# A change to a kernel

A Trainium2 kernel in Tile. Each change is traced through the code before it is run; then its result is given, and at the end why.

## The inputs

From the reference program:

~~~python
D_MODEL = 1024
BATCH = 1
SEQ = 1024
DEPTH = 2
EPS = 1e-6
ROPE_THETA = 10000.0
MASK_VALUE = -1e30
DN_HEADS = 4
DN_DK = 128
DN_DV = 128
DN_CONV = 4
DN_CHUNK = 64
SC_CHANNELS = 512
SC_CONV = 3
HG_HEADS = 4
HG_DK = 128
HG_DV = 128
HG_CHUNK = 64
SWA_PATTERNS = ((128, 1), (512, 4), (2048, 16))
SWA_HEADS = 4
SWA_DH = 128
FFN_HIDDEN = -(-8 * D_MODEL // (3 * 256)) * 256
DN_W = DN_HEADS * DN_DK
DN_VW = DN_HEADS * DN_DV
AB_SPLITS = (2 * DN_W + DN_VW, DN_VW, DN_HEADS, DN_HEADS, SC_CHANNELS, SC_CHANNELS, SC_CHANNELS)
AB_IN = sum(AB_SPLITS)
AB_OUT = DN_VW + SC_CHANNELS
HG_W = HG_HEADS * HG_DK
HG_VW = HG_HEADS * HG_DV
SWA_W = len(SWA_PATTERNS) * SWA_HEADS * SWA_DH
CD_SPLITS = (HG_W, HG_W, HG_VW, HG_VW, SWA_W, SWA_W, SWA_W)
CD_IN = sum(CD_SPLITS)
CD_OUT = HG_VW + SWA_HEADS * SWA_DH
N_EVEN = (DEPTH + 1) // 2
N_ODD = DEPTH // 2
kernel_name = 'hybrid_deltanet_shortconv_hgrn2_dilated_swa'
_drawn_inputs = setup_inputs
def setup_inputs(seed: int = 0) -> dict:
    key = jax.random.key(seed)
    keys = iter(jax.random.split(key, 24))
    f32 = jnp.float32
    def dense(shape, fan_in):
        return jax.random.normal(next(keys), shape, f32) * (fan_in ** -0.5)
    def gain(shape):
        return 1.0 + 0.02 * jax.random.normal(next(keys), shape, f32)
    x = jax.random.normal(next(keys), (BATCH, SEQ, D_MODEL), f32)
    norm_mix_g = gain((DEPTH, D_MODEL))
    norm_ffn_g = gain((DEPTH, D_MODEL))
    norm_final_g = gain((D_MODEL,))
    ab_w_in = dense((N_EVEN, D_MODEL, AB_IN), D_MODEL)
    dn_conv_w = dense((N_EVEN, DN_CONV, 2 * DN_W + DN_VW), DN_CONV)
    dn_a_log = jnp.log(jax.random.uniform(next(keys), (N_EVEN, DN_HEADS), f32, 1.0, 16.0))
    dt = jnp.exp(jax.random.uniform(next(keys), (N_EVEN, DN_HEADS), f32, math.log(1e-3), math.log(1e-1)))
    dn_dt_bias = dt + jnp.log(-jnp.expm1(-dt))
    dn_norm_g = gain((N_EVEN, DN_DV))
    sc_conv_w = dense((N_EVEN, SC_CONV, SC_CHANNELS), SC_CONV)
    ab_w_out = dense((N_EVEN, AB_OUT, D_MODEL), AB_OUT)
    cd_w_in = dense((N_ODD, D_MODEL, CD_IN), D_MODEL)
    hg_lower_bounds = 0.1 * jax.random.normal(next(keys), (N_ODD, HG_W), f32)
    hg_norm_g = gain((N_ODD, HG_DV))
    cd_w_out = dense((N_ODD, CD_OUT, D_MODEL), CD_OUT)
    ffn_w_gate = dense((DEPTH, D_MODEL, FFN_HIDDEN), D_MODEL)
    ffn_w_up = dense((DEPTH, D_MODEL, FFN_HIDDEN), D_MODEL)
    ffn_w_down = dense((DEPTH, FFN_HIDDEN, D_MODEL), FFN_HIDDEN)
    return {'x': x, 'norm_mix_g': norm_mix_g, 'norm_ffn_g': norm_ffn_g, 'norm_final_g': norm_final_g,
            'ab_w_in': ab_w_in, 'dn_conv_w': dn_conv_w, 'dn_a_log': dn_a_log, 'dn_dt_bias': dn_dt_bias,
            'dn_norm_g': dn_norm_g, 'sc_conv_w': sc_conv_w, 'ab_w_out': ab_w_out,
            'cd_w_in': cd_w_in, 'hg_lower_bounds': hg_lower_bounds, 'hg_norm_g': hg_norm_g,
            'cd_w_out': cd_w_out, 'ffn_w_gate': ffn_w_gate, 'ffn_w_up': ffn_w_up, 'ffn_w_down': ffn_w_down}
def setup_inputs(seed=0):
    import zlib
    import numpy as np
    out = dict(_drawn_inputs(seed))
    spreads = {}
    factors = {'norm_ffn_g': 3.262, 'norm_final_g': 2.998, 'dn_norm_g': 7.178, 'hg_norm_g': 8.0}
    for name, (base, spread) in spreads.items():
        noise = np.random.default_rng([zlib.crc32(name.encode()), seed]).standard_normal(out[name].shape)
        drawn = base * np.exp(spread * noise) if base else spread * noise
        out[name] = jnp.asarray(drawn.astype(out[name].dtype))
    for name, factor in factors.items():
        out[name] = (out[name] * factor).astype(out[name].dtype)
    return out
~~~

## The kernel

This version passes the check below. Parts that the changes do not touch are left out, as marked.

~~~python
from contextlib import ExitStack
import numpy as np
import concourse.bass as bass
import concourse.tile as tile
from concourse import mybir
from concourse._compat import with_exitstack
F32 = mybir.dt.float32
F32R = mybir.dt.float32r
I32 = mybir.dt.int32
AF = mybir.ActivationFunctionType
ALU = mybir.AluOpType
PSUM = bass.MemoryType.PSUM
DRAM = bass.MemoryType.DRAM
MULT, ADD, SUB, MAX, MIN = ALU.mult, ALU.add, ALU.subtract, ALU.max, ALU.min
P = 128
T_LEN = 1024
DM = 1024
KT = DM // P
NH = 2
HT = 512
ALL = slice(0, HT)
EPS = 1e-6
# ... lines 23 to 28 stand in the diff
LV_SMALL = (1, 2, 4, 8, 16)
CX = 3 * P + P + 96
def weight_chunks():
    n = [("ab", j) for j in range(16)] + [("abg", j) for j in range(12)] + [("abo", j) for j in range(8)]
    n += [("cd", j) for j in range(52)] + [("cdo", j) for j in range(8)]
    for layer in range(2):
        n += [("g", layer, f) for f in range(NF)] + [("u", layer, f) for f in range(NF)]
# ... lines 36 to 42 stand in the diff
    def pool(name, side="left", space=None):
        kw = {} if space is None else {"space": space}
        if space is None:
            kw["side"] = side
        if space is not DRAM:
            kw["reuse_waits"] = "tile"
        return tc.tile_pool(name=name, bufs=1, **kw)
    hnp = ctx.enter_context(pool("hnp"))
    ring = ctx.enter_context(pool("ring", side="right"))
    const = ctx.enter_context(pool("const", side="right"))
    ps = ctx.enter_context(pool("ps", space=PSUM))
    dr = ctx.enter_context(pool("dr", space=DRAM))
# ... lines 55 to 63 left out
    V.memset(onesn, 1.0 / DM)
# ... lines 65 to 67 left out
    def psg():
        return ps.tile([P, HT], F32, tag="g", name="psg", bufs=2)
    def psu():
        return ps.tile([P, HT], F32, tag="u", name="psu", bufs=3)
    def psm():
        return ps.tile([P, HT], F32, tag="m", name="psm", bufs=3)
    def split(hi, lo, src, eng=V):
        S.copy(hi, src)
        eng.tensor_tensor(lo, src, hi.bitcast(F32), op=SUB)
    def unit():
        return ring.tile([P, 2, DM], F32R, tag="w", name="w", bufs=4)
    def wload(*names):
        us = []
        for n in names:
            us.append(unit())
            raw = ring.tile([P, DM], F32, tag="raw", name="raw", bufs=2)
            dma(raw, w_all[W_AT[n]])
            split(us[-1][:, 0, :], us[-1][:, 1, :], raw)
        return us
    def wk(w, i):
        return tuple(w[i][:, z, :].rearrange("p (k c) -> p k c", k=KT) for z in range(2))
    def mm3(o, terms, first=True, last=True, **kw):
        n = len(terms)
        for i, (lh, ll, rh, rl) in enumerate(terms):
            T.matmul(o, lh, rh, start=first and i == 0, stop=False, **kw)
            T.matmul(o, lh, rl, start=False, stop=False, **kw)
            T.matmul(o, ll, rh, start=False, stop=last and i == n - 1, **kw)
    def hk(hn, z, k):
        return hn[k // KH][z][:, k % KH, :]
    def proj(w, hn, order=range(KT), o=None, first=True, last=True):
        o = psu() if o is None else o
        mm3(o, [(w[0][:, k, :], w[1][:, k, :], hk(hn, 0, k), hk(hn, 1, k)) for k in order], first, last)
        return o
    def quarter(pool_=None, name="hn"):
        p, n = (hnp, 8) if pool_ is None else (pool_, 6)
        return tuple(p.tile([P, KH, HT], F32R, tag="hn", name=name + "hl"[z], bufs=n) for z in range(2))
    hd = [[dr.tile([P, KT, HT], F32, name=f"hd{j}{i}") for i in range(NH)] for j in range(3)]
    cat = [[dr.tile([KT, P, HT], F32, name=f"cat{i}{j}") for j in range(NH)] for i in range(2)]
    class Trunk:
        def __init__(self, es):
            self.hp = es.enter_context(pool("trunk", side="right"))
            self.short = es.enter_context(ExitStack())
            self.p = self.short.enter_context(pool("tmp", side="right"))
            self.h = {}
            self.acc, self.sq = {}, {}
        def tmp(self, tag, shape=(HT,), bufs=1, dt=F32):
            return self.p.tile([P] + list(shape), dt, tag=tag, name=tag, bufs=bufs)
        def begin(self, half, src, ds=range(KT)):
            self.h[half] = [self.hp.tile([P, KH, HT], F32, tag=f"h{half}{i}", name=f"h{half}{i}", bufs=1)
                            for i in range(2)]
            self.load(half, src, ds)
        def load(self, half, src, ds):
            for d in ds:
# ... lines 121 to 137 stand in the diff
        def rms(self, half, cols=ALL, between=lambda: None):
            a = self.acc[half][:, cols]
            q = self.sq.pop(half)
            if cols.stop == HT:
                del self.acc[half]
            n = (cols.stop - cols.start) // P
            st = psm()
            for i, x in enumerate((a, q)):
                for j in range(n):
                    T.matmul(st[:, j:j + 1], x[:, j * P:(j + 1) * P], onesn, start=i + j == 0, stop=i == 1,
                             skip_group_check=True)
            v = self.tmp("v4", (4,), 2)[:, 0:n]
            V.tensor_scalar(v, st[:, 0:n], EPS, None, op0=ADD)
            r = self.tmp("r4", (4,), 2)[:, 0:n]
            G.tensor_tensor(r, v, mhalf[:, 0:n], op=ALU.pow)
            between()
            return r
        def spread(self, r):
            n = r.shape[1]
            pb = psm()[:, 0:n * P]
            for j in range(n):
                T.matmul(pb[:, j * P:(j + 1) * P], r[:, j:j + 1].to_broadcast([P, P]), ident, start=True, stop=True)
            return pb
        def save(self, half, d, dst):
            dma(dst[:, d, :], self.at(half, d))
        def scale(self, half, row, pb, ks=range(KT)):
            for k in ks:
                h = self.at(half, k)
                V.scalar_tensor_tensor(h, h, vec[:, row + k:row + k + 1], pb, op0=MULT, op1=MULT)
        def norm(self, half, row, dg=None):
            pb = self.spread(self.rms(half) if dg is None else dg)
            hn = [quarter(), quarter()]
            for k in range(KT):
                self.scale(half, row, pb, (k,))
                split(hk(hn, 0, k), hk(hn, 1, k), self.at(half, k))
            return hn
    def splits(q, src, ks=((0, 2), (2, 4)), eng=V):
        for a, b in ks:
            split(q[0][:, a:b, :], q[1][:, a:b, :], src[:, a:b, :], eng)
    def norm_first(tr, row, dg):
        pb = tr.spread(dg)
        b11, b21 = quarter(), quarter()
        for i, q in enumerate((b11, b21)):
            for k in (0, 2):
                tr.scale(0, row, pb, range(i * KH + k, i * KH + k + 2))
                splits(q, tr.h[0][i], ((k, k + 2),))
        return b11, b21
    class Up:
# ... lines 186 to 191 stand in the diff
            self.loads = 0
        def raw(self, kind, f, spare=False):
            t = self.left.tile([P, DM], F32, tag="spare", name="raw", bufs=1) if spare else \
                ring.tile([P, DM], F32, tag="raw", name="raw", bufs=2)
            dma(t, w_all[W_AT[kind, self.layer, f]])
            return t
        def take(self):
            self.n += 1
            i = self.n - 9
            return self.right.tile([P, 2, DM], F32R, tag=f"w{i % 6}", name="w", bufs=1) if i >= 0 and i % 6 < 2 else unit()
        def part(self, f, src, left, right, later=None, u=None):
            u = u or self.take()
            c = slice(0 if left else HT, DM)
            if later:
                S.copy(u[:, 0, c], src[:, c])
                later(lambda: V.tensor_tensor(u[:, 1, c], src[:, c], u[:, 0, c].bitcast(F32), op=SUB))
            else:
                split(u[:, 0, c], u[:, 1, c], src[:, c])
            self.named(f, u, left, right)
        def named(self, f, u, left, right):
            v = u.rearrange("p z (k c) -> p z k c", k=KT)
            for i, n in enumerate((left, right)):
                if n:
                    self.units[f][n] = tuple(v[:, z, i * KH:(i + 1) * KH] for z in range(2))
        def sums(self, a, b):
            s = self.left.tile([P, DM], F32, tag="s", name="ws", bufs=1)
            G.tensor_tensor(s[:, HT:], b[:, :HT], b[:, HT:], op=ADD)
            G.tensor_tensor(s[:, :HT], s[:, HT:], a[:, :HT], op=SUB)
            return s
        def part_a(self, f, a):
            self.part(f, a, "a11", "a12")
        def part_b(self, f, s):
            self.part(f, s, "s2", "s1")
        def part_c(self, f, a, b):
            G.tensor_tensor(b[:, :HT], a[:, :HT], b[:, :HT], op=SUB)
            self.part(f, b, "s3", "a22")
        def part_d(self, f, a, s):
            G.tensor_tensor(a[:, HT:], a[:, HT:], s[:, :HT], op=SUB)
            self.part(f, a, None, "s4")
        def weights(self, f):
            self.loads += 2
            a, b = self.raw("g", f, self.loads % 3 == 2), self.raw("u", f, self.loads % 3 == 0)
            self.part_a(f, a)
            s = self.sums(a, b)
            self.part_b(f, s)
            self.part_c(f, a, b)
            self.part_d(f, a, s)
        def prod(self, o, f, name, b, first=True, last=True):
            w = self.units[f][name]
            mm3(o, [(w[0][:, k, :], w[1][:, k, :], b[0][:, k, :], b[1][:, k, :]) for k in range(KH)], first, last,
                skip_group_check=True)
        def p1(self, f, b):
            self.x[f] = psu()
            self.prod(self.x[f], f, "a11", b)
        def p2(self, f, b, y):
            self.y[f] = y
            self.prod(y, f, "a12", b)
        def snap(self, f):
            g = self.g1[f] = self.gate()
            S.copy(g, self.x[f])
            return g
        def add11(self, f, g):
            V.tensor_tensor(g, g, self.y.pop(f), op=ADD)
# ... lines 255 to 268 stand in the diff
            S.copy(s, self.x[f])
        def p7(self, f, t3):
            self.prod(self.x[f], f, "s3", t3, first=False)
            c = self.c22[f] = self.kept(f >= 3, "c22")
            S.copy(c, self.x[f])
            V.tensor_tensor(c, c, self.z[f], op=ADD)
        def hidden(self):
            return self.right.tile([P, HT], F32, tag="hid", name="hid", bufs=4)
        def end(self, f, t4, b22):
            x, z = self.x.pop(f), self.z.pop(f)
            self.prod(x, f, "a22", t4, first=False)
# ... lines 280 to 285 stand in the diff
            V.tensor_tensor(h, self.u2.pop(f), z, op=ADD)
# ... lines 287 to 292 stand in the diff
            return todo[0]
        def run(self, tr, row, b11, b21, hx, close, left, right):
            E = mybir.EngineType
            with tc.manual_schedule(engines={E.PE, E.DVE, E.Activation, E.Pool}):
                b22, t3, t4 = self.turn(tr, row, b11, b21, hx, close, left, right)
            t1, t2 = self.t12
            self.weights(3)
            self.p7(2, t3)
            for f in range(3, NF):
                if f > 3:
                    self.weights(f)
# ... lines 304 to 316 stand in the diff
            xa = hx.tile([P, 2, DM], F32, tag="hn", name="xa", bufs=6)
            xu = hx.tile([P, 2, DM], F32R, tag="hn", name="xu", bufs=6)
            for i, kind in enumerate("gu"):
                dma(xa[:, i, :], w_all[W_AT[kind, self.layer, 1]])
            ga, sa = xa[:, 0, :], xa[:, 1, :]
            w2 = self.raw("g", 2, True)
            u0, g0 = (ring.tile([P, DM], F32, tag="raw", name="raw", bufs=2) for _ in range(2))
            dma(g0, w_all[W_AT["g", self.layer, 0]])
            dma(u0, w_all[W_AT["u", self.layer, 0]])
            V.tensor_tensor(sa[:, HT:], sa[:, :HT], sa[:, HT:], op=ADD)
            sub(V, sa[:, :HT], sa[:, HT:], ga[:, :HT])
            split(xu[:, 0, :], xu[:, 1, :], sa)
# ... lines 329 to 337 left out
            dg = tr.rms(1, between=low)
            self.p2(0, b21, psg())
            pb = tr.spread(dg)
            self.p1(1, b11)
            self.p2(1, b21, psg())
            self.p1(2, b11)
            self.p2(2, b21, psm())
            tr.short.close()
            self.snaps = left("snaps")
            (a0, b0), (a1, b1) = tr.h[0], tr.h[1]
            lo, hi = slice(0, 2), slice(2, 4)
            t1, b22 = quarter(name="t1"), quarter(name="b22")
            t2, t3, t4 = quarter(hx, "t2"), quarter(hx, "t3"), quarter(hx, "t4")
            self.t12 = t1, t2
            def comb(t, dst, x, y, between=lambda: None):
                for c in (lo, hi):
                    sub(V, dst[:, c, :], x[:, c, :], y[:, c, :])
                    high(t, dst, (c,))
                    if c is lo:
                        between()
            def high(t, src, cs=(lo, hi)):
                for c in cs:
                    S.copy(t[0][:, c, :], src[:, c, :])
            def rest(t, src):
                for c in (lo, hi):
                    sub(V, t[1][:, c, :], src[:, c, :], t[0][:, c, :].bitcast(F32))
# ... lines 364 to 371 left out
            u1 = self.raw("u", 1)
            tr.scale(1, row, pb, range(KH, KT))
            low = self.prepared(0, g0, None, "s4")
            low()
            u2 = self.raw("u", 2)
            sub(G, u1[:, :HT], ga[:, :HT], u1[:, :HT])
            rest(t1, a0)
            self.p5(0, t1, psm())
            self.p5(1, t1, psm())
            g.append(self.snap(1))
            comb(t2, a0, b1, a0)
            rest(t2, a0)
            self.add11(0, g[0])
            g.append(self.snap(2))
            high(b22, b1)
            V.tensor_tensor(sa[:, HT:], u2[:, :HT], u2[:, HT:], op=ADD)
# ... lines 388 to 392 left out
            comb(t3, a1, b1, a1, low)
            self.p6(1, t2)
            rest(t3, a1)
            self.p5(2, t1, psg())
            low = self.prepared(1, u1, "s3", "a22")
            comb(t4, b0, b0, a0, low)
            self.p6(2, t2)
            rest(t4, b0)
            rest(b22, b1)
            close()
            self.right = right("up")
            us = [self.take()]
            self.first = [self.hidden()]
            self.p7(0, t3)
            us.append(self.take())
            self.right.tile([P, 32], F32, name="pad")
            self.p7(1, t3)
            self.add11(1, g[1])
            self.gate11(0)
            self.gate11(1)
            low = self.prepared(1, s, None, "s4", us[0])
            low()
            low = self.prepared(2, u2, "s3", "a22", us[1])
            low()
            self.add11(2, g[2])
            self.part(2, w2, None, "s4")
            self.end(0, t4, b22)
            self.gate11(2)
# ... lines 421 to 489 stand in the diff
            if k // KH not in qs:
                qs[k // KH] = quarter()
            f = hp.tile([P, HT], F32, tag="m", name="cin", bufs=4 - layer)
            dma(f, cat_d[k])
            split(hk(qs, 0, k), hk(qs, 1, k), f)
        tr.begin(half, src)
        for d0 in range(0, KT, 2):
            w = wload((name, d0), (name, d0 + 1))
            for i in range(2):
                o = proj(wk(w, i), qs, order, psg() if i else psu())
                h = tr.at(half, d0 + i)
                V.tensor_tensor(h, h, o, op=ADD)
                tr.piece(half, d0 + i)
                tr.save(half, d0 + i, hd[2 * layer][half])
                yield
    def mixer_ab(hn, rb, hp, tr, first, second, close):
        scr_n = dr.tile([4, 32, 32, 32], F32, name="scr_n")
        scr_y = dr.tile([4, 32, 32, 32], F32, name="scr_y")
        scr_c = dr.tile([8, P, 4, CX], F32, name="scr_c")
        scr_d = dr.tile([4, 8, P], F32, name="scr_d")
        scr_z = dr.tile([NH, P, 4, HT], F32, name="scr_z")
        catd = cat[0]
        front = ExitStack()
        fp = front.enter_context(pool("front"))
        masks = fp.tile([P, 2, P], F32, name="masks")
        dma(masks.rearrange("p a b -> p (a b)"), c_f[:, C_TRI:C_RM])
# ... lines 516 to 518 left out
        wqk, wvz = first
        def lead(o, half, carry=None):
# ... lines 521 to 528 left out
        os3 = [proj(wk(wqk, 0), hn[0]), proj(wk(wqk, 1), hn[0])]
        r = tr.rms(0)
        os3.append(proj(wk(wvz, 0), hn[0], range(KH), last=False))
        pb = tr.spread(r)
        proj(wk(wvz, 0), hn[0], range(KH, KT), os3[2], first=False)
        second(0)
        S.copy(rb[0], pb)
        for which, o in enumerate(os3):
            early[0, which] = lead(o, 0)
        early[0, 3] = proj(wk(wvz, 1), hn[0])
# ... lines 539 to 545 left out
        with ExitStack() as es:
# ... lines 547 to 552 left out
            raw = fp.tile([P, KT, 8], F32, name="wba_raw")
# ... lines 554 to 557 left out
            def scalars():
                with ExitStack() as e2:
# ... lines 560 to 574 left out
                    t1, t2, t3, t4 = (bp.tile([P, 8, 4], F32, name=f"bt{i}") for i in range(4))
# ... lines 576 to 624 left out
            def short_conv(tick):
# ... lines 626 to 630 left out
                for hh in range(2):
                    wb = wload(("abg", 2 * hh), ("abg", 2 * hh + 1))
                    for i in range(2):
# ... lines 634 to 637 left out
                        for half in range(NH):
# ... lines 639 to 646 left out
                            for j in range(3):
                                src = cs[:, half * HT + j:half * HT + j + HT]
# ... lines 649 to 654 left out
                            ob = halves(wk(wb, i), half)
# ... lines 656 to 661 left out
            if True:
                ap_ = ea.enter_context(pool("apool", side="right"))
                def at(tag, shape=(HT,), bufs=2, p=ap_):
                    return p.tile([P] + list(shape), F32, tag=tag, name=tag, bufs=bufs)
                def conv_silu(h, which, w, half, carry, d):
# ... lines 667 to 673 left out
                    for j in range(4):
                        src = xp[:, j:j + HT]
# ... lines 676 to 741 left out
                def step(u, i):
                    k = plan.get(u, "AxBx")[i]
                    if k == "S":
                        next(sc_, None)
                    elif k in waiting and waiting[k]:
                        g = waiting[k].pop(0)
                        next(g, None)
                        if k == "A":
                            waiting["B"].append(g)
                for u in range(8):
# ... lines 752 to 766 left out
                    waiting["A"].append(chunk_mats(h, half, kk, v))
            def inverses():
# ... lines 769 to 783 left out
                with ExitStack() as e2:
# ... lines 785 to 813 left out
                    for i in range(2):
                        yts.append(xp_.tile([P, 4, P], F32, name=f"yt{i}"))
                        G.memset(yts[i], 0.0)
                        x64s.append(xp_.tile([64, 4, 64], F32, name=f"x64{i}"))
# ... lines 818 to 822 left out
            def delta(yd, xd, load_al, load_cx):
# ... lines 824 to 910 left out
                            V.scalar_tensor_tensor(sn[:, h, :], sp_[:, h, :], sca["gt"][:, c, h:h + 1],
                                                   p2[:, h * P:(h + 1) * P], op0=MULT, op1=ADD)
# ... lines 913 to 949 left out
                def levels(*fs):
                    fs = [(f, c) for f, c in fs if 0 <= c < 8]
# ... lines 952 to 989 left out
    def mixer_cd(hn, hp, second, close):
# ... lines 991 to 995 left out
        with ExitStack() as es:
# ... lines 997 to 1015 left out
            raw = vec[:, R_LB:R_LB + 4]
# ... lines 1017 to 1051 left out
            def hgrn(h, half, states):
# ... lines 1053 to 1079 left out
                def blocks(od, a, x):
# ... lines 1081 to 1144 left out
                last = half == NH - 1
# ... lines 1146 to 1188 left out
            def hgrn_gates():
                ws = [wload(("cd", 12 + 2 * i), ("cd", 13 + 2 * i)) for i in range(2)]
# ... lines 1191 to 1205 left out
            def swa_v(p, tick):
                w = wload(*(("cd", 40 + p * 4 + i) for i in range(4)))
                v = [u.rearrange("p z (k e) -> p z k e", k=2) for u in w]
                def part(o, tt, ks):
                    t = slice(tt % 4 * P, tt % 4 * P + P)
                    mm3(o, [(hk(hn[tt // 4], 0, k)[:, t], hk(hn[tt // 4], 1, k)[:, t], v[k // 2][:, 0, k % 2],
                             v[k // 2][:, 1, k % 2]) for k in ks], ks[0] == 0, ks[-1] == KT - 1)
# ... lines 1213 to 1258 left out
            class Attend:
# ... lines 1260 to 1264 left out
                def blocks(self, n):
# ... lines 1266 to 1319 left out
            def combine(h, g, ol, sums):
                t, st = [ol], [sums]
                for p in range(2):
                    a = tl(f"cm{p}", (4, 132))
                    dma(a[:, :, 0:P + 2],
                        scr_o[h, p, g * HT:(g + 1) * HT].rearrange("(j i) d -> i j d", i=P)[:, :, 0:P + 2])
                    t.append(a)
                    st.append(a[:, :, P:P + 2])
                yield
                mx, dn, w3, tmp = tl("mx", (4,)), tl("dn", (4,)), tl("w3", (3, 4)), tl("tmp4", (4,))
                V.tensor_tensor(mx, st[0][:, :, 0], st[1][:, :, 0], op=MIN)
                V.tensor_tensor(mx, mx, st[2][:, :, 0], op=MIN)
                for p in range(3):
                    V.tensor_tensor(w3[:, p, :], st[p][:, :, 0], mx, op=SUB)
                S.activation(w3, w3, AF.Exp, scale=-1.0)
                for p in range(3):
                    d = dn if p == 0 else tmp
                    V.tensor_tensor(d, w3[:, p, :], st[p][:, :, 1], op=MULT)
                    if p:
                        V.tensor_tensor(dn, dn, tmp, op=ADD)
                V.reciprocal(tmp, dn)
                for p in range(3):
                    V.tensor_tensor(w3[:, p, :], w3[:, p, :], tmp, op=MULT)
                    V.tensor_tensor(t[p][:, :, 0:P], t[p][:, :, 0:P],
                                    w3[:, p, :, None].to_broadcast([P, 4, P]), op=MULT)
                    if p:
                        V.tensor_tensor(t[0][:, :, 0:P], t[0][:, :, 0:P], t[p][:, :, 0:P], op=ADD)
                yield
                yield
                o = psu()
                for j in range(4):
                    T.transpose(o[:, j * P:(j + 1) * P], t[0][:, j, 0:P], ident)
                go = tl("sw", bufs=2)
                S.copy(go, o)
                dma(catd[g][4 + h], go)
# ... lines 1355 to 1426 left out
    tr = Trunk(es)
# ... lines 1428 to 1431 left out
    hn = [[quarter(), quarter()] for _ in range(NH)]
# ... lines 1433 to 1437 left out
        V.scalar_tensor_tensor(lo, x, g, hi.bitcast(F32), op0=MULT, op1=SUB)
    def second(step, r=[]):
# ... lines 1440 to 1448 left out
    def coming(name):
        u, raw = unit(), ring.tile([P, DM], F32, tag="raw", name="raw", bufs=2)
# ... lines 1451 to 1467 left out
    first = [[arrived(*w0)], []]
# ... lines 1469 to 1482 left out
    squares(0, range(5, KT))
    residual = x_t
    def finish(half, dg):
        pb = tr.spread(dg)
        for k in range(KT):
            tr.scale(half, R_FIN, pb, (k,))
            if k % 2:
                dma(out[half, k - 1:k + 1].rearrange("k p t -> p k t"), tr.h[half][k // KH][:, k % KH - 1:k % KH + 1, :])
    def gain(half, d, cols=ALL):
        h = tr.at(half, d)[:, cols]
        S.activation(h, h, AF.Copy, scale=vec[:, R_FIN + d:R_FIN + d + 1])
    def scaled(half, cols, pb):
        for a, b in ((0, 4), (4, 6), (6, 8)):
            h = tr.h[half][a // KH][:, a % KH:a % KH + b - a, cols]
            V.tensor_tensor(h, h, pb[:, None, :].to_broadcast([P, b - a, pb.shape[1]]), op=MULT)
            dma(out[half, a:b, :, cols].rearrange("k p t -> p k t"), h)
    for layer in range(2):
        if layer == 0:
            mixer_ab(hn, rb, hp, tr, first, second, es.close)
        else:
            dg1 = tr.rms(1)
            mes = ExitStack()
            hp = mes.enter_context(pool("mix"))
            mixer_cd(hn, hp, lambda: hn.append(tr.norm(1, R_MIX + KT, dg1)), es.close)
        es = ExitStack()
        tr = Trunk(es)
        row = R_FFN + layer * KT
        for half in range(NH):
            steps = out_proj(("abo", "cdo")[layer], cat[layer][half], tr, residual[half],
                             (4, 5, 6, 7, 0, 1, 2, 3), half, hp)
            for d, _ in enumerate(steps):
                if half == 1 and d == 1:
                    dg = tr.rms(0)
                if half == 1 and d == 2:
                    b1 = norm_first(tr, row, dg)
        mes.close()
        hes = ExitStack()
        with ExitStack() as fes:
            hx = hes.enter_context(pool("hx"))
            up = Up(layer, fes.enter_context(pool("sums")))
            up.run(tr, row, *b1, hx, es.close, lambda n: fes.enter_context(pool(n)),
                   lambda n: fes.enter_context(pool(n, side="right")))
        es = ExitStack()
        nxt = []
        with ExitStack() as fes:
            tr = Trunk(es)
            hr = fes.enter_context(pool("hr"))
            for half in range(NH):
# ... lines 1531 to 1550 stand in the diff
def shape_constants():
    i = np.arange(P)
    cf = np.zeros((P, C_END), np.float32)
    cf[:, C_ID:C_ID + P] = np.eye(P)
    cf[:, C_TRI:C_TRI + P] = i[:, None] <= i[None, :]
    cf[:, C_DM:C_DM + P] = np.where(i[:, None] <= i[None, :], 0.0, NEG)
    cf[:, C_DIA:C_DIA + 32] = (i % 32)[:, None] == np.arange(32)[None, :]
    cf[0:8, C_SEL:C_SEL + 8] = np.eye(8)
    cf[8:16, C_SEL:C_SEL + 8] = np.eye(8)
    cf[:, C_SWA:C_SWA + P] = np.where(i[None, :] >= i[:, None], 0.0, NEG)
    cf[:, C_SWA + P:C_SWA + 2 * P] = np.where(i[None, :] <= i[:, None], 0.0, NEG)
    same = (i[:, None] // 64) == (i[None, :] // 64)
    cf[:, C_SW2:C_SW2 + P] = np.where(same & (i[None, :] <= i[:, None]), 0.0, NEG)
    cf[:, C_RM:C_RM + HT] = (np.arange(HT) % P != 0)
    ci = np.zeros((P, 5, 32), np.int32)
    s, t = (i % 32)[:, None], np.arange(32)[None, :]
    for n, b in enumerate(LV_SMALL):
        ci[:, n, :] = (s // (2 * b) == t // (2 * b)) & (s % (2 * b) < b) & (t % (2 * b) >= b)
    inv = (10000.0 ** (-np.arange(64) * 2.0 / P)).astype(np.float32)
    ang = np.arange(T_LEN, dtype=np.float32)[None, :] * inv[:, None]
    c, sn = np.cos(ang.astype(np.float64)), np.sin(ang.astype(np.float64))
    rope = np.zeros((P, 2, T_LEN), np.float32)
    rope[:64, 0], rope[64:, 0] = c, c
    rope[:64, 1], rope[64:, 1] = -sn, sn
    return [cf, ci, rope]
def laid_out(i):
    def cols(w, n):
        return w.reshape(KT, P, n, P).transpose(2, 1, 0, 3).reshape(n, P, DM)
    ab, cd = i["ab_w_in"][0], i["cd_w_in"][0]
    cd = cols(cd, 52)
    for n, m in VGROUPS:
        cd[n:n + m] = cd[n:n + m].reshape(m, P, m, KT // m, P).transpose(2, 1, 3, 0, 4).reshape(m, P, DM)
    blocks = [cols(ab[:, :2048], 16), cols(ab[:, 2056:], 12), cols(i["ab_w_out"][0], 8),
              cd, cols(i["cd_w_out"][0], 8)]
    for layer in range(2):
# ... lines 1586 to 1595 stand in the diff
        "norm_mix_g", "norm_ffn_g", "norm_final_g", "dn_conv_w", "sc_conv_w", "dn_norm_g", "hg_norm_g",
# ... lines 1597 to 1603 stand in the diff
    from concourse.bass_utils import run_bass_kernel_spmd as _run
    nc = _bacc.Bacc("TRN2", target_bir_lowering=False, num_devices=1)
    arrays, args = {}, []
    for i, a in enumerate(laid_out({k: np.asarray(v) for k, v in inputs.items()})):
        arrays[f"in_{i}_dram"] = a
        args.append(nc.dram_tensor(f"in_{i}_dram", a.shape, mybir.dt.from_np(a.dtype), kind="ExternalInput").ap())
    args.append(nc.dram_tensor("out_0_dram", (NH, KT, P, HT), F32, kind="ExternalOutput").ap())
    with _tile.TileContext(nc) as tc:
        hybrid_trunk_kernel(tc, *args)
    r = _run(nc, [arrays], core_ids=[0])
    o = r.results[0]["out_0_dram"]
    return np.ascontiguousarray(o.transpose(0, 3, 1, 2)).reshape(1, T_LEN, DM)
~~~

## The check

Each version is built for the chip and then run in the instruction-level simulator with its race detector on. The run must end, and the outputs must be finite and agree with the reference within bounds. A version can fail by a data race, a semaphore race, a deadlock, NaN or inf, wrong values, a read of memory that it has not written, or a refusal by the build. The simulator fills memory that was never written with NaN and refuses most reads of bytes that still belong to an earlier tile. Tile gives a tile its slot at its first write; tiles of one tag take their slots in the order in which the code first writes them, while other ready work may be reordered; a deadlock over slots is found when the kernel is built. The race detector takes semaphore waits and drains, with what follows from them, as order. Queue order serves between TensorE's matmuls and transposes, except in the row-tile case below; on another engine it does not order a compute instruction's write after an earlier compute instruction's read, whatever the distance. It also counts as data races, when nothing orders them, two engines on one PSUM bank and 32-partition quadrant, reads included; two matmuls from different row tiles of one tiling mode into one bank and quadrant; and two Pool instructions in which different Q7 cores both read or both write the same 16 partitions, the cores being counted from each operand's start partition. A wait on an engine's compute instruction covers its earlier compute instructions. Most reads of SBUF or PSUM bytes last written under another tensor's name are refused, padding included.

## Change 1, to the kernel above

~~~diff
--- before.py
+++ after.py
@@ -23,6 +23,8 @@
 NEG = -1e30
 NF = 22
 KH = KT // 2
+ND = 4 * (NF // 2) * P
+SB = 256
 VGROUPS = ((8, 2), (10, 2), (40, 4), (44, 4), (48, 4))
 R_MIX, R_FFN, R_FIN, R_CONV, R_SC, R_DNG, R_HGG, R_LB, R_ADT, R_END = 0, 16, 32, 40, 88, 100, 101, 102, 106, 114
 C_ID, C_DIA, C_SEL, C_SWA, C_SW2, C_TRI, C_DM, C_RM, C_END = 0, 128, 160, 168, 424, 552, 680, 808, 1320
@@ -36,7 +38,7 @@
     return {k: i for i, k in enumerate(n)}
 W_AT = weight_chunks()
 @with_exitstack
-def hybrid_trunk_kernel(ctx: ExitStack, tc: tile.TileContext, x_t, w_all, w_four, w_down, w_ba, vecs, c_f, c_i, c_rope, out):
+def hybrid_trunk_kernel(ctx: ExitStack, tc: tile.TileContext, x_t, w_all, w_down, w_ba, vecs, c_f, c_i, c_rope, out):
     nc = tc.nc
     V, S, G, T = nc.vector, nc.scalar, nc.gpsimd, nc.tensor
     dma = nc.sync.dma_start
@@ -121,17 +123,18 @@
                 dma(self.at(half, d), src[:, d, :])
         def at(self, half, d):
             return self.h[half][d // KH][:, d % KH, :]
-        def piece(self, half, d, eng=None, cols=ALL):
+        def piece(self, half, d, eng=None, cols=ALL, n=None):
+            n = d if n is None else n
             src = self.at(half, d)[:, cols]
             if half not in self.acc:
                 self.acc[half] = self.tmp("acc", bufs=2)
             a = self.acc[half][:, cols]
-            if d == 0:
+            if n == 0:
                 S.activation(a, src, AF.Square)
                 return
             q = self.tmp("sq", bufs=2)[:, cols]
             S.activation(q, src, AF.Square)
-            if d == KT - 1:
+            if n == KT - 1:
                 self.sq[half] = q
             else:
                 (eng or G).tensor_tensor(a, a, q, op=ADD)
@@ -186,6 +189,9 @@
         def __init__(self, layer, left):
             self.layer, self.left, self.n = layer, left, 0
             self.hid = dr.tile([NH, NF, P, HT], F32, name=f"hid{layer}")
+            self.ts = dr.tile([4, NF // 2, P, HT], F32, name=f"ts{layer}")
+            self.sums_d = dr.tile([4, P, ND], F32, name=f"sd{layer}")
+            self.tiles, self.blocks = {}, 0
             self.units = {f: {} for f in range(NF)}
             self.x, self.y, self.z, self.u2, self.g1, self.c22 = {}, {}, {}, {}, {}, {}
             self.snaps = self.right = None
@@ -255,14 +261,16 @@
         def gate11(self, f):
             S.activation(self.g1[f], self.g1[f], AF.Silu)
         def gate(self):
-            return self.snaps.tile([P, HT], F32, tag="gt", name="gt", bufs=3)
+            return self.scratch("gt")
+        def scratch(self, name):
+            return self.snaps.tile([P, HT], F32, tag="kl", name=name, bufs=6)
         def p5(self, f, t1, z):
             self.z[f] = z
             self.prod(z, f, "s1", t1)
         def kept(self, left, name):
             if left:
-                return self.snaps.tile([P, HT], F32, tag="kl", name=name, bufs=3)
-            return self.right.tile([P, HT], F32, tag="kr", name=name, bufs=4)
+                return self.scratch(name)
+            return self.right.tile([P, HT], F32, tag="kr", name=name, bufs=2)
         def p6(self, f, t2):
             self.prod(self.x[f], f, "s2", t2, first=False)
             s = self.u2[f] = self.kept(f < 3, "u2")
@@ -280,6 +288,7 @@
             h = self.first.pop() if self.first else self.hidden()
             V.tensor_tensor(h, self.g1.pop(f), x, op=MULT)
             dma(self.hid[0, f], h)
+            self.tiles[f] = [h]
             self.prod(z, f, "s4", b22, first=False)
             del self.units[f]
             h = self.hidden()
@@ -287,6 +296,34 @@
             S.activation(h, h, AF.Silu)
             G.tensor_tensor(h, h, self.c22.pop(f), op=MULT)
             dma(self.hid[1, f], h)
+            self.tiles[f].append(h)
+        def combine(self, f):
+            h0, h1 = self.tiles.pop(f)
+            g = f - NF // 2
+            t = self.scratch("td")
+            if g < 0:
+                V.tensor_tensor(t, h1, h0, op=SUB)
+                dma(self.ts[0, f], t)
+                return
+            dma(t, self.ts[0, g])
+            t3, t4 = self.scratch("td"), self.scratch("td")
+            dma(t3, self.hid[1, g])
+            V.tensor_tensor(t, h1, t, op=SUB)
+            V.tensor_tensor(t3, h1, t3, op=SUB)
+            V.tensor_tensor(t4, h0, t, op=SUB)
+            for i, x in enumerate((t, t3, t4)):
+                dma(self.ts[i + 1, g], x)
+        def sums_down(self, upto):
+            while self.blocks < upto:
+                c = slice(self.blocks * SB, (self.blocks + 1) * SB)
+                a = self.right.tile([P, 4, SB], F32, tag="sd", name="sd", bufs=1)
+                dma(a, w_down[self.layer].rearrange("x y p n -> p (x y) n")[:, :, c])
+                V.tensor_tensor(a[:, 3], a[:, 2], a[:, 3], op=ADD)
+                V.tensor_tensor(a[:, 2], a[:, 0], a[:, 2], op=SUB)
+                V.tensor_tensor(a[:, 0], a[:, 3], a[:, 0], op=SUB)
+                V.tensor_tensor(a[:, 1], a[:, 1], a[:, 0], op=SUB)
+                dma(self.sums_d.rearrange("s p n -> p s n")[:, :, c], a)
+                self.blocks += 1
         def prepared(self, f, src, left, right, u=None):
             todo = []
             self.part(f, src, left, right, todo.append, u)
@@ -304,13 +341,19 @@
                 self.p1(f, b11)
                 self.p2(f, b21, psm())
                 g = self.snap(f)
+                if f == 3:
+                    self.combine(0)
+                    self.combine(1)
                 self.end(f - 1, t4, b22)
                 self.add11(f, g)
                 self.gate11(f)
                 self.p6(f, t2)
                 self.p5(f, t1, psg())
                 self.p7(f, t3)
+                self.combine(f - 1)
+                self.sums_down((f - 2) * (ND // SB) // (NF - 3))
             self.end(NF - 1, t4, b22)
+            self.combine(NF - 1)
         def turn(self, tr, row, b11, b21, hx, close, left, right):
             def sub(eng, dst, x, y):
                 eng.tensor_tensor(dst, x, y, op=SUB)
@@ -421,69 +464,89 @@
             self.end(1, t4, b22)
             self.loads = 2
             return b22, t3, t4
-    def down(layer, hid, tr, hx, hr, src, step, after):
-        slots = {}
-        kinds = iter("hhhhxxhhxxx" + "xhhxxxxxhhh")
+    def down(layer, up, tr, hx, hr, src, step, after):
+        NK = NF // 2
+        places = iter("hhhhxx" "hhxxxx" "hhhhxx" "hhxxxx" "hhhhxx" "hhxxxx" "xxhhhh")
+        x = [psu(), psm(), psm(), psm()]
+        z = [psg(), psg(), psu(), psu()]
         def weights(src, n):
             w = unit()
             raw = ring.tile([P, DM], F32, tag="raw", name="raw", bufs=2)
             dma(raw[:, 0:n], src)
             split(w[:, 0, 0:n], w[:, 1, 0:n], raw[:, 0:n])
             return w
-        def operand(half, i):
-            p, b = (hx, 6) if next(kinds) == "x" else (hnp, 8)
-            q = slots[half, i] = p.tile([P, KH, HT], F32R, tag="hn", name="hidq", bufs=b)
+        def operand(src, i):
+            n = min(2, NK - 2 * i)
+            p, b = (hx, 6) if next(places) == "x" else (hnp, 8)
+            q = p.tile([P, KH, HT], F32R, tag="hn", name="hidq", bufs=b)
             raw = hr.tile([P, 2, HT], F32, tag="hr", name="hr", bufs=2)
-            dma(raw, hid[half, 2 * i:2 * i + 2].rearrange("f p t -> p f t"))
-            split(q[:, 0:2, :], q[:, 2:4, :], raw)
-        def term(wh, wl, half, f, cols=ALL):
-            q = slots[half, f // 2]
-            return wh, wl, q[:, f % 2, cols], q[:, 2 + f % 2, cols]
-        def finish(half, d, o, cols=ALL):
+            dma(raw[:, 0:n], src[2 * i:2 * i + n].rearrange("f p t -> p f t"))
+            split(q[:, 0:n, :], q[:, 2:2 + n, :], raw[:, 0:n])
+            return q
+        def add(half, d, o, cols=ALL, done=True):
             h = tr.at(half, d)[:, cols]
             with tc.high_priority(offset=100):
                 V.tensor_tensor(h, h, o[:, cols], op=ADD)
-            after(half, d, cols)
-        def last(half, d, part):
+            if done:
+                after(half, d, cols)
+        def last(part, d):
             a, b = slice(0, HT // 2), slice(HT // 2, HT)
             with tc.manual_schedule(engines={mybir.EngineType.PE}):
                 oa, ob = psu(), psm()
-                part(oa, range(NF), a)
-                finish(half, d, oa, a)
-                part(ob, range(4), b)
-                r = tr.rms(half, a)
-                part(ob, range(4, 12), b)
-                scaled(half, a, tr.spread(r))
-                part(ob, range(12, NF), b)
-                finish(half, d, ob, b)
-                scaled(half, b, tr.spread(tr.rms(half, b)))
-        for half in range(NH):
-            os = [psu(), psg(), psu(), psg()]
-            for i in range(NF // 2):
-                operand(half, i)
-                w = weights(w_four[layer, i], DM)
-                v = w.rearrange("p z (f d c) -> p z f d c", f=2, d=4)
-                for d in range(4):
-                    mm3(os[d], [term(v[:, 0, f, d, :], v[:, 1, f, d, :], half, 2 * i + f) for f in range(2)],
-                        i == 0, i == NF // 2 - 1)
-                if i == NF // 4:
-                    tr.load(half, src[half], range(KT))
-                step(half, i)
-            for d in range(4):
-                finish(half, d, os[d])
-            for d in range(4, KT):
-                ws = [weights(w_down[layer, d - 4, :, f0 * P:min(f0 + 8, NF) * P], min(8, NF - f0) * P)
-                      for f0 in range(0, NF, 8)]
-                def part(o, fs, cols=ALL):
-                    mm3(o[:, cols], [term(ws[f // 8][:, 0, f % 8 * P:(f % 8 + 1) * P],
-                                          ws[f // 8][:, 1, f % 8 * P:(f % 8 + 1) * P], half, f, cols) for f in fs],
-                        fs[0] == 0, fs[-1] == NF - 1)
-                if (layer, half, d) == (1, 1, KT - 1):
-                    last(half, d, part)
+                part(oa, range(NK), a)
+                add(1, d, oa, a)
+                part(ob, range(3), b)
+                r = tr.rms(1, a)
+                part(ob, range(3, 7), b)
+                scaled(1, a, tr.spread(r))
+                part(ob, range(7, NK), b)
+                add(1, d, ob, b)
+                scaled(1, b, tr.spread(tr.rms(1, b)))
+        def s1_done(q):
+            if layer == 1 and q == 3:
+                add(1, q, z[q], done=False)
+        def s3_done(q):
+            add(1, q + 4, x[q], done=False)
+            add(1, q + 4, z[q])
+        wd, sd = w_down[layer], up.sums_d
+        b1, b2 = slice(0, NK), slice(NK, NF)
+        products = (
+            (wd[0, 0], up.hid[0, b1], x, True, lambda q: add(0, q, x[q], done=False)),
+            (wd[0, 1], up.hid[0, b2], z, True, lambda q: add(0, q, z[q])),
+            (sd[3], up.ts[0], z, True, s1_done),
+            (sd[0], up.ts[1], x, False, lambda q: add(1, q, x[q], done=False)),
+            (sd[2], up.ts[2], x, False, s3_done),
+            (wd[1, 1], up.ts[3], x, False, lambda q: add(0, q + 4, x[q])),
+            (sd[1], up.hid[1, b2], z, False, lambda q: add(1, q, z[q])))
+        ops = {0: [operand(products[0][1], i) for i in range(6)]}
+        for n, (w_src, _, banks, new, then) in enumerate(products):
+            ops[n + 1] = []
+            ws = {}
+            def at(t):
+                if t // 8 not in ws:
+                    m = min(DM, ND - t // 8 * DM)
+                    ws[t // 8] = weights(w_src[:, t // 8 * DM:t // 8 * DM + m], m)
+                return ws[t // 8], slice(t % 8 * P, (t % 8 + 1) * P)
+            for q in range(4):
+                def part(o, ks, cols=ALL, first=new):
+                    for k in ks:
+                        w, c = at(q * NK + k)
+                        b = ops[n][k // 2]
+                        mm3(o[:, cols], [(w[:, 0, c], w[:, 1, c], b[:, k % 2, cols], b[:, 2 + k % 2, cols])],
+                            first and k == 0, k == NK - 1, skip_group_check=True)
+                        t = q * NK + k
+                        if t % 7 == 3 and t < 42 and n + 1 < len(products):
+                            ops[n + 1].append(operand(products[n + 1][1], t // 7))
+                if (layer, n, q) == (1, len(products) - 1, 3):
+                    last(lambda o, ks, cols: part(o, ks, cols, True), q)
                     continue
-                o = psu() if d % 2 else psm()
-                part(o, range(NF))
-                finish(half, d, o)
+                part(banks[q], range(NK))
+                then(q)
+                if n == 0 and q == 0:
+                    for half in range(NH):
+                        tr.load(half, src[half], range(KT))
+                if n == len(products) - 1:
+                    step(q)
     def out_proj(name, cat_d, tr, src, order, half, hp):
         qs = {}
         for k in order:
@@ -1531,20 +1594,20 @@
                 tr.begin(half, None, ())
             def after(half, d, cols):
                 with tc.high_priority(offset=100):
-                    tr.piece(half, d, cols=cols)
+                    tr.piece(half, d, cols=cols, n=(d + half * KH) % KT)
                 if layer == 0:
                     tr.save(half, d, hd[1][half])
                 elif half == 1:
                     gain(half, d, cols)
-            def step(half, i):
-                if half == 1 and i == 1:
+            def step(q):
+                if q == 0:
                     nxt.append(tr.rms(0))
-                if half == 1 and i == NF // 2 - 1:
+                if q == 1:
                     if layer == 0:
                         nxt.append(tr.norm(0, R_MIX + KT, nxt.pop()))
                     else:
                         finish(0, nxt.pop())
-            down(layer, up.hid, tr, hx, hr, hd[2 * layer], step, after)
+            down(layer, up, tr, hx, hr, hd[2 * layer], step, after)
         hes.close()
         hn, residual = nxt, hd[1]
     es.close()
@@ -1586,10 +1649,8 @@
         blocks += [cols(i["ffn_w_gate"][layer], NF), cols(i["ffn_w_up"][layer], NF)]
     w_all = np.concatenate(blocks, axis=0)
     down = i["ffn_w_down"]
-    w_four = np.ascontiguousarray(down.reshape(2, NF // 2, 2, P, 2, 4 * P)[..., 0, :].transpose(0, 1, 3, 2, 4)).reshape(
-        2, NF // 2, P, DM)
-    w_down = np.ascontiguousarray(down.reshape(2, NF, P, KT, P).transpose(0, 3, 2, 1, 4)[:, 4:]).reshape(
-        2, 4, P, NF * P)
+    w_down = np.ascontiguousarray(down.reshape(2, 2, NF // 2, P, 2, 4, P).transpose(0, 4, 1, 3, 5, 2, 6)).reshape(
+        2, 2, 2, P, ND)
     x_t = np.ascontiguousarray(i["x"][0].reshape(NH, HT, KT, P).transpose(0, 3, 2, 1))
     w_ba = np.ascontiguousarray(ab[:, 2048:2056].reshape(KT, P, 8).transpose(1, 0, 2))
     rows = np.concatenate([i[n].reshape(-1, P) for n in (
@@ -1597,7 +1658,7 @@
         "hg_lower_bounds")], axis=0)
     adt = np.concatenate([i["dn_a_log"][0], i["dn_dt_bias"][0]])
     vecs = np.concatenate([rows.T, np.broadcast_to(adt, (P, 8))], axis=1)
-    return [x_t, w_all, w_four, w_down, w_ba, np.ascontiguousarray(vecs)] + shape_constants()
+    return [x_t, w_all, w_down, w_ba, np.ascontiguousarray(vecs)] + shape_constants()
 def kernel(**inputs):
     import concourse.bacc as _bacc
     import concourse.tile as _tile
~~~

### Trace

1. The hunks in order.
   - Constants ND = 4·11·128 = 5632 and SB = 256; the argument `w_four` goes.
   - `piece` gains an ordinal `n`.
   - `Up` gains the DRAM tiles `ts`, `sums_d`, plus `tiles` and `blocks`.
   - Tag "gt" (3) merges into "kl" (3 to 6); "kr" goes from 4 to 2.
   - `end` records hidden tiles; `combine` and `sums_down` are added, with tag "sd".
   - `run` calls them.
   - `down` is rewritten as seven products over x = psu + 3 psm and z = 2 psg + 2 psu.
   - `after` passes `n`; `step` takes q.
   - The host layout of `w_down` becomes [2,2,2,P,5632].

2. Layout and algebra. The reshape is (layer, f-block, k, p, d-block, q, c), and the transpose gives [layer, d-block, f-block, p, (q k c)]. So `wd[0,0]`, `wd[0,1]`, `wd[1,0]`, `wd[1,1]` are A11, A12, A21, A22. `sums_down` makes a[3] = A21+A22 = S1, a[2] = A11−A21 = S3, a[0] = S1−A11 = S2, a[1] = A12−S2 = S4. `combine` makes ts[0] = B12−B11 = T1, ts[1] = B22−T1 = T2, ts[2] = B22−B12 = T3, ts[3] = B21−T2 = −T4. The product table then gives C11 = P1+P2, C12 = (P1+P6)+(P5+P3), C22 = (P1+P6+P7)+P5 and C21 = P1+P6+P7−P4. The signs agree.

3. Accumulation across reads. x is started in product 0 and continued with `new` False in 3, 4 and 5. The skill's PSUM page says that a matmul without `first_mm` adds where the bit is set, and that other engines' accesses leave the bits alone. Each x and z owns a whole bank, so no other start clears it. z restarts in product 2 after P2 was added, and continues in product 6. In layer 1, q = 3, `s1_done` adds P5 early and `last` starts fresh banks with `first` True. The sums hold.

4. Do PSUM banks run out? psu holds x0, z2, z3; psm holds x1 to x3; psg holds z0, z1: all 8. Inside `down`, `psm()` is next asked for in product 6 by `rms(0)`, whereas x is read for the last time in product 5 by `add(0, q + 4, x[q])`. `last` wants one psu and psm tiles, and x0 to x3 are free by then. No slot cycle.

5. "hn" slots. `places` has 7·6 = 42 letters, matching 6 initial operands plus 6 in each of six products (t = 3, 10, 17, 24, 31, 38, so i = 0..5). Held in hnp: 4+2 = 6 of 8 in products 0/1, 2+4 in 1/2, and so on up to 2+4 in 5/6. In hx: 2+4 = 6 of 6 each time. Layer 0's norm at product 6, q = 1 takes 4 beside P6's 4, giving 8 of 8. The odd last operand has n = 1, writes q[:,0] and q[:,2], and k = 10 reads exactly those.

6. Weight units. Tiles t = 0..43 give t//8 = 0..5; the last unit has 5632−5120 = 512 columns, t = 40..43. Slices stay inside. Four "w" slots serve at most two live units plus the next.

7. "kl" = 6 slots. Before f = 3: three gates and u2[0..2] make 6. After end(0) and end(1), gate 2 and u2[2] remain; snap(3) and the two td tiles make 5. In late trips gate, c22 and three td make 5. "kr" = 2: c22[0], c22[1]; c22[2] follows end(0); u2[3] follows; one at a time after that. Enough.

8. "hid" = 4: end(0) and end(1) fill it. combine(0) and combine(1) come before end(2), and later each combine(f−1) follows end(f−1). `sums_down` at f = 3 gives 22//19 = 1 block and at f = 21 gives 19·22//19 = 22, all of ND/SB = 22. Tag "sd" adds 4096 bytes, against two "kr" tiles of 2048 removed. These are balanced.

9. Square sums. Half 0 finishes d = 0..3 in product 1 and 4..7 in product 5, n = 0..7. Half 1 finishes d = 4..7 in product 4, with n = (d+4)%8 = 0..3, then d = 0..3 with n = 4..7. The accumulator starts at n = 0 and `sq` is kept at n = 7, before each rms.

10. Who writes the residual `h` before `add` reads it? The caller makes the tiles with `tr.begin(half, None, ())`; `ds` is empty, so `load` issues no DMA. In `down` the only load is

    `part(banks[q], range(NK))` / `then(q)` / `if n == 0 and q == 0:` / `tr.load(half, src[half], range(KT))`.

    Trip n = 0, q = 0: part fills x[0]; then `then(0)` is product 0's lambda, `add(0, q, x[q], done=False)`, which issues `V.tensor_tensor(h, h, o[:, cols], op=ADD)` on `tr.at(0, 0)`. That is h[0][0][:, 0, :], 128 partitions × 512 floats. Only after this, in code order, does `tr.load` write d = 0.

11. Could Tile put the DMA first? `with tc.high_priority(offset=100)` only raises the add. Dependencies follow the traced order: the DMA writes bytes that the add has read and written, so it waits for the add. In the previous version the load stood at `i == NF // 4`, ahead of every `finish`; that order is gone here.

12. Consequence. The new Trunk's h00 tile gets its slot with this very add, and its input is a region no instruction of this tile wrote. The right side of SBUF has had earlier tiles there (the closed trunk, "up" and others), so the bytes are either another tile's or never written. Afterwards the DMA also overwrites the sum, so P1 would be lost from C11 at q = 0: finite but wrong, later. For q = 1..3 and all other adds, the load comes first.

13. Weighing. Slots, banks, algebra and ordinals close. The read in step 10 happens in layer 0 on every schedule, at the first drain of product 0, before any output is written. NaN and wrong values would be downstream of it. The forecast is a refused read of memory that the tile has not written.

Verdict before the run: it reads memory that it has not written, or goes out of bounds (chance of passing: 3 in 100).

### Result

The version read memory that it had not written, or went out of bounds.

~~~text
RuntimeError: Attempt to read data for sbuf tensor h00_7813 (id: 899) accessed memory that's potentially conflicting with
  - w_7475 (line 207, id: 865)
  - w_7626 (line 207, id: 883)
~~~

## Trying a fix

Steps 10 to 12 found this fault. The refused read is the first add on `h00_7813`, issued by `then(0)` ahead of `tr.load`; `w_7475` and `w_7626` are tiles from line 207, the return of `take`, whose bytes h00 inherits. The residual load must precede that add.

~~~diff
--- before.py
+++ after.py
@@ -542,8 +542,8 @@
                     continue
                 part(banks[q], range(NK))
-                then(q)
                 if n == 0 and q == 0:
                     for half in range(NH):
                         tr.load(half, src[half], range(KT))
+                then(q)
                 if n == len(products) - 1:
                     step(q)
~~~

The load becomes the first write of every residual tile in both halves, so each add depends on its DMA and no later load erases a sum. No tile, bank or byte is added. The load still follows the matmuls of `part` in code, so the operand DMAs before it keep their places. The remaining risk is a second fault that the stop in layer 0 hid, in the later products, layer 1's `last` or the precision of the sums. Chance of passing: 80 in 100.

The patched version passed the check.

The run confirms that the residual load, placed before `then(q)`, cures the refused read, and that no second fault shows in the later products, in layer 1's `last` or in the precision of the sums under the check's bounds; the patched version was not run on a chip. No needless order is added: at n = 0, q = 0 the add now waits for its own row's DMA. No part of the change is given up.

## Why change 1 failed

The deciding rule is the check's: most reads of SBUF bytes last written under another tile's name are refused, and this add's read of `h` is one. Before the change, each half's loads stood inside the loop over i, and its adds came only after that loop.

By the code a chip would be harmed too: the add would take stale weight bytes, and the later DMA would then overwrite row 0, dropping P1 from the sum (not run).

The trace in hindsight. Steps 10 and 11 decided the case and hold: step 10 by the place of `then(q)` and the empty `ds`, step 11 by closing the escape through `high_priority`. The message settles step 12's either-or: the bytes were another tile's. Step 12's second fault, the DMA overwriting the first sum, is absent from the patched version, where row 0 is loaded before its add. Step 7's count for the tag "kl" leans partly on lines of `turn` that are left out.

To carry over. When a rewrite turns one final add into partial adds that start earlier, find for each accumulated row the load that fills it and check that it stands before the first add in code order, including the first loop trip.
